# A change to a kernel

A Trainium2 kernel in Tile. Each change is traced through the code before it is run; then its result is given, and at the end why.

## The inputs

From the reference program:

~~~python
D_MODEL = 1024
BATCH = 1
SEQ = 256
DEPTH = 2
MLA_HEADS = 8
QK_NOPE = 64
QK_ROPE = 32
V_HEAD = 64
Q_LORA = 256
KV_LORA = 256
ROPE_THETA = 10000.0
ATTN_BLOCK = 128
SC_GROUPS = 8
SC_WIDTH = 512
SC_K = 3
CF_GROUPS = 8
CF_WIDTH = 512
CF_K = 31
GM_GROUPS = 4
GM_WIDTH = 512
GM_CHUNK = 128
N_BRANCH = 4
FFN_HIDDEN = -(-8 * D_MODEL // (3 * 256)) * 256
N_IN = Q_LORA + KV_LORA + QK_ROPE + 3 * SC_WIDTH + 2 * CF_WIDTH + 2 * GM_WIDTH + N_BRANCH * D_MODEL
EPS = 1e-6
kernel_name = "hybrid_gated_parallel_encoder"
_drawn_inputs = setup_inputs
def setup_inputs(seed: int = 0) -> dict:
    key = jax.random.key(seed)
    ks = iter(jax.random.split(key, 40))
    def nrm(shape, scale):
        return jax.random.normal(next(ks), shape, jnp.float32) * scale
    def gain(shape):
        return 1.0 + nrm(shape, 0.05)
    L, D = DEPTH, D_MODEL
    x = jax.random.normal(next(ks), (BATCH, SEQ, D), jnp.float32)
    offs = jax.random.randint(next(ks), (BATCH, 1), 0, SEQ, dtype=jnp.int32)
    positions = jnp.arange(SEQ, dtype=jnp.int32)[None, :] + offs
    return {
        "x": x,
        "positions": positions,
        "norm_mix_pre": gain((L, D)),
        "w_in": nrm((L, D, N_IN), D ** -0.5),
        "mla_q_norm": gain((L, Q_LORA)),
        "w_uq": nrm((L, Q_LORA, MLA_HEADS * (QK_NOPE + QK_ROPE)), Q_LORA ** -0.5),
        "mla_kv_norm": gain((L, KV_LORA)),
        "w_ukv": nrm((L, KV_LORA, MLA_HEADS * (QK_NOPE + V_HEAD)), KV_LORA ** -0.5),
        "w_o_mla": nrm((L, MLA_HEADS * V_HEAD, D), (MLA_HEADS * V_HEAD) ** -0.5),
        "sc_conv_w": nrm((L, SC_K, SC_WIDTH), SC_K ** -0.5),
        "w_o_sc": nrm((L, SC_WIDTH, D), SC_WIDTH ** -0.5),
        "cf_conv_w": nrm((L, CF_K, CF_WIDTH), CF_K ** -0.5),
        "cf_conv_b": nrm((L, CF_WIDTH), 0.02),
        "cf_ln_g": gain((L, CF_WIDTH)),
        "cf_ln_b": nrm((L, CF_WIDTH), 0.02),
        "w_o_cf": nrm((L, CF_WIDTH, D), CF_WIDTH ** -0.5),
        "gm_ln_g": gain((L, GM_WIDTH)),
        "gm_ln_b": nrm((L, GM_WIDTH), 0.02),
        "gm_ws": nrm((L, GM_GROUPS, GM_CHUNK, GM_CHUNK), GM_CHUNK ** -0.5),
        "gm_bs": 1.0 + nrm((L, GM_GROUPS, GM_CHUNK), 0.02),
        "w_o_gm": nrm((L, GM_WIDTH, D), GM_WIDTH ** -0.5),
        "gate_b": nrm((L, N_BRANCH, D), 0.02),
        "w_out": nrm((L, D, D), D ** -0.5),
        "norm_mix_post": gain((L, D)),
        "norm_ffn_pre": gain((L, D)),
        "w_ffn_in": nrm((L, D, 2 * FFN_HIDDEN), D ** -0.5),
        "w_ffn_out": nrm((L, FFN_HIDDEN, D), FFN_HIDDEN ** -0.5),
        "norm_ffn_post": gain((L, D)),
    }
def setup_inputs(seed=0):
    import zlib
    import numpy as np
    out = dict(_drawn_inputs(seed))
    spreads = {}
    factors = {'mla_q_norm': 8.0,
     'mla_kv_norm': 7.617,
     'cf_conv_b': 3.09,
     'cf_ln_b': 5.963,
     'gm_ln_b': 5.527,
     'gm_bs': 5.712,
     'gate_b': 5.902,
     'cf_ln_g': 3.222,
     'gm_ln_g': 3.612}
    for name, (base, spread) in spreads.items():
        noise = np.random.default_rng([zlib.crc32(name.encode()), seed]).standard_normal(out[name].shape)
        drawn = base * np.exp(spread * noise) if base else spread * noise
        out[name] = __import__('jax').numpy.asarray(drawn.astype(out[name].dtype))
    for name, factor in factors.items():
        out[name] = (out[name] * factor).astype(out[name].dtype)
    return out
~~~

## The kernel

This version passes the check below. Parts that the changes do not touch are left out, as marked.

~~~python
# ... lines 1 to 6 stand in the diff
from concourse import mybir
from concourse.masks import make_identity
from concourse._compat import with_exitstack
F32 = mybir.dt.float32
F32R = mybir.dt.float32r
I32 = mybir.dt.int32
# ... lines 13 to 15 left out
P = 128
L = 2
D = 1024
S = 256
T = S // P
# ... lines 21 to 25 left out
CFK = 31
CPAD = CFK // 2
FH = 2816
EPS = 1e-6
NCOL = 148
UW = 2048
FIRST = 544
# ... lines 33 to 35 left out
BRANCHES = (("sc", 1), ("gm", 3), ("mla", 0), ("cf", 2))
def unit_list():
    u = []
    def add(src, r0, r1, cols):
        u.append((src, r0, r1, cols))
# ... lines 41 to 48 left out
    for j in range(2):
        add("w_in", 0, D, slice(O_GMU + 256 * j, O_GMU + 256 * (j + 1)))
    add("w_uq", 0, 256, slice(0, 768))
    add("w_ukv", 0, 256, slice(0, 1024))
    for j in range(2):
        for o in (O_SCC, O_SCX):
            add("w_in", 0, D, slice(o + 256 * j, o + 256 * (j + 1)))
    for j in range(2):
        add("w_in", 0, D, slice(O_SCB + 256 * j, O_SCB + 256 * (j + 1)))
    for b, gi in BRANCHES:
        for n in range(2):
            o = O_GATE + gi * D + 512 * n
            for r0 in (0, 512):
                add("w_in", r0, r0 + 512, slice(o, o + 512))
            add("w_o_" + b, 0, 512, slice(512 * n, 512 * (n + 1)))
    for n in range(2):
        for r0 in (0, 512):
            add("w_out", r0, r0 + 512, slice(512 * n, 512 * (n + 1)))
    for o in (0, FH):
        for r0 in (0, 512):
            add("w_ffn_in", r0, r0 + 512, slice(o, o + 512))
    for j in range(1, FH // 512):
        for o in (0, FH):
            for r0 in (0, 512):
                add("w_ffn_in", r0, r0 + 512, slice(o + 512 * j, o + 512 * (j + 1)))
    for r0 in (0, 512):
        add("w_ffn_in", r0, r0 + 512, [o + c for o in (0, FH) for c in range(FH // 512 * 512, FH)])
    for j in range(FH // 256):
        add("w_ffn_out", 256 * j, 256 * (j + 1), slice(0, D))
    return u
def unit_width(u):
    _, r0, r1, cols = u
    n = len(cols) if isinstance(cols, list) else cols.stop - cols.start
    return (r1 - r0) // P * n
# ... lines 83 to 105 stand in the diff
        return f"{s}_{cnt[0]}"
    def slot(dt=F32, s="s"):
        return sb.tile([P, 512], dt, tag="s", name=nm(s), bufs=B_SLOT)
    def big(s="h"):
# ... lines 110 to 121 stand in the diff
    for w in widths:
        offs.append(offs[-1] + w)
    NU = len(units)
    class Weights:
# ... lines 126 to 132 stand in the diff
            t = sb.tile([P, UW], F32, tag="raw", name=nm("raw"), bufs=B_RAW)
            o = (l * offs[-1] + offs[u]) * P
            src = wts[o : o + w * P].rearrange("(p w) -> p w", w=w)
            step = FIRST if i == 0 else w
# ... lines 137 to 142 stand in the diff
            lo = sb.tile([P, UW], F32R, tag="lo", name=nm("lo"), bufs=B_HI)
            raw = self.raw.pop(i)
            step = FIRST if i == 0 else 1024
# ... lines 146 to 161 stand in the diff
            self.n += 1
            drain(self.splits.pop(i))
            w = widths[i % NU]
            return tuple(a[:, :w].rearrange("p (k n) -> p k n", n=n) for a in self.parts.pop(i))
        def free(self, n=1):
            self.nf += n
            self.fill()
    W = Weights()
    def split(hi, lo, src):
        act.copy(hi, src)
# ... lines 172 to 187 stand in the diff
    act.activation(warm, mhalf, AF.Gelu_apprx_tanh)
    def rstd_of(r, ms, eps=EPS):
        pool.tensor_scalar(r, ms, eps, None, op0=ALU.add)
        pool.tensor_tensor(r, r, mhalf[:, : ms.shape[-1]], op=ALU.pow)
    x = cp.tile([P, T, D], F32, name="x")
    def gain(l, i):
        g = sb.tile([P, D], F32, tag="gain", name=nm("gain"), bufs=B_GAIN)
        load(g, rows[l : l + 1, i * D : (i + 1) * D].partition_broadcast(P))
        return g
    def brow(l, i):
        g = slot(s="brow")
        o = 4 * D + 512 * i
        load(g, rows[l : l + 1, o : o + 512].partition_broadcast(P))
        return g
    def gate_row(l, gi, n):
        g = slot(s="brow")
        o = 4 * D + 4 * 512 + D * gi + 512 * n
        load(g, rows[l : l + 1, o : o + 512].partition_broadcast(P))
        return g
    load(x[:, 0, :], x_in[0:P, :])
    g_pre = gain(0, 0)
    for _ in range(2):
        W.load(W.nd)
        W.nd += 1
    load(x[:, 1, :], x_in[P : 2 * P, :])
    for _ in range(2):
        W.load(W.nd)
        W.nd += 1
    qk0 = brow(0, 0)
    ident = cp.tile([P, P], F32, name="ident")
    make_identity(nc, ident)
    colt = cp.tile([P, L, NCOL], F32, name="colt")
# ... lines 220 to 237 stand in the diff
        dve.tensor_scalar(n, n, magic, None, op0=ALU.subtract)
# ... lines 239 to 251 stand in the diff
    def pre_norm(t, g):
        h = big()
        ss = small(1)
        r = small(1)
        act.activation(h, x[:, t, :], AF.Square, scale=D ** -0.5, accum_out=ss)
        rstd_of(r, ss)
        for j in range(2):
            c = slice(512 * j, 512 * (j + 1))
# ... lines 260 to 270 stand in the diff
        ss = small(2)
        s1 = small(1)
        r = small(1)
        for j in range(2):
            c = slice(512 * j, 512 * (j + 1))
            sq = slot(s="sq")
            act.activation(sq, banks[j], AF.Square, scale=D ** -0.5, accum_out=ss[:, j : j + 1])
            if j == 0:
                pool.tensor_scalar(s1, ss[:, 0:1], EPS, None, op0=ALU.add)
            dve.tensor_tensor(y[:, c], banks[j], g[:, c], op=ALU.mult)
        rstd_of(r, ss[:, 1:2], s1)
        for j in range(2):
            c = slice(512 * j, 512 * (j + 1))
            dve.scalar_tensor_tensor(x[:, t, c], y[:, c], r, x[:, t, c], op0=ALU.mult, op1=ALU.add)
            if store:
                nc.sync.dma_start(out[t * P : (t + 1) * P, c], x[:, t, c])
    pre = {}
    def ht(t, k):
        return hth[:, t, k, :], htl[:, t, k, :]
    def b_unit():
        wh, wl = W.use(256)
        b = bank()
        for f in range(2):
            c = slice(f * P, (f + 1) * P)
            o = b[:, f * S : (f + 1) * S].rearrange("p (t n) -> p t n", n=P)
# ... lines 296 to 328 stand in the diff
        cw = hcol[:, l, 0:124].rearrange("p (f k) -> p f k", k=CFK)
        cfb = colt[:, l, 124:128]
        cfg_, cfbb = colt[:, l, 128:132], colt[:, l, 132:136]
        scw = colt[:, l, 136:148].rearrange("p (f k) -> p f k", k=3)
        ops = {}
        qc = [slot(F32R, "cth") for _ in range(2)]
        ql = [slot(F32R, "ctl") for _ in range(2)]
        vn = []
        krs = []
        def mla_pre(t, b0, b1):
            ss = small(2)
            r = small(2)
            cn = slot(s="cn")
            kr = small(DR, "kr")
            for j, b in enumerate((b0, b1)):
                act.activation(cn[:, 256 * j : 256 * (j + 1)], b[:, :256], AF.Square, scale=1.0 / 16, accum_out=ss[:, j : j + 1])
                act.copy(kr[:, 16 * j : 16 * (j + 1)], b[:, 256:272])
            rstd_of(r, ss)
            for j, b in enumerate((b0, b1)):
                c = slice(256 * j, 256 * (j + 1))
                dve.scalar_tensor_tensor(cn[:, c], b[:, :256], r[:, j : j + 1], norm_qk[:, c], op0=ALU.mult, op1=ALU.mult)
# ... lines 350 to 361 stand in the diff
            r = small(1)
            dve.bn_stats(st, src)
            dve.bn_aggr(mv, st)
            rstd_of(r, mv[:, 1:2])
            return mv, r
        def gm_pre(t, b):
# ... lines 368 to 370 left out
            dve.scalar_tensor_tensor(gv, gv, mv[:, 0:1], gm[0], op0=ALU.subtract, op1=ALU.mult)
            dve.scalar_tensor_tensor(gv, gv, r, gm[1], op0=ALU.mult, op1=ALU.add)
            vn.append(gv)
        ua, uv = [], []
        norm_qk = brow(l, 0) if l else qk0
        gm = []
        def gm_rows():
            gm.extend(brow(l, i) for i in (1, 2, 3))
            gm.append(slot(s="wst"))
            load(gm[3], wst[l])
        trs = []
        def compressed(t):
            drain(pre[t])
            bs = [bank(), bank()]
            for k in range(KD):
                lh, ll = ht(t, k)
                if t == 0 and k % 3 == 0:
                    ua.append(W.use(544))
                wh, wl = ua[k // 3]
                for n in range(2):
                    o, c = bs[n][:, :272], slice(272 * n, 272 * (n + 1))
# ... lines 392 to 401 stand in the diff
                if t == 0:
                    uv.append(W.use(512))
                group(b, [ht(t, 4 * u + k) + (uv[u][0][:, k, :], uv[u][1][:, k, :]) for k in range(4)], u == 0, u == 1)
                if t == T - 1:
                    W.free()
            gm_pre(t, b)
        steps = [(compressed, t) for t in range(T)] + [(gated, t) for t in range(T)]
        if l == 0:
            first()
# ... lines 411 to 426 stand in the diff
            b = b_unit()
            th = slot(s="th")
            act.activation(th, b, AF.Tanh, scale=0.5)
            b = b_unit()
            dve.scalar_tensor_tensor(zc[j], th, 1.0, b, op0=ALU.add, op1=ALU.mult)
        def split_op(name, j, src):
            hi, lo = slot(F32R, name + "h"), slot(F32R, name + "l")
            split(hi, lo, src)
# ... lines 435 to 445 stand in the diff
                    continue
                a, e = max(0, CPAD - k), min(S, S + CPAD - k)
                for j in range(2):
# ... lines 449 to 463 stand in the diff
                mv, r = layer_stats(b)
# ... lines 465 to 481 stand in the diff
            u = slot(s="gu")
            act.activation(u, b, AF.Gelu_apprx_tanh)
            ug.append(u)
# ... lines 485 to 496 stand in the diff
                for t in range(T):
                    tt = slice(t * P, (t + 1) * P)
# ... lines 499 to 506 stand in the diff
        qs, kss, vs = [], [], []
        def q3(a):
            return a[:, :384].rearrange("p (h d) -> p h d", d=DQ)
        def rope(dst1, dst2, r1, r2, c, s):
            n = 1
            for d in r1.shape[1:]:
# ... lines 513 to 515 left out
            if len(r1.shape) == 3:
                tv = [a.rearrange("p (h d) -> p h d", d=16) for a in tv]
            dve.tensor_tensor(tv[0], r1, c, op=ALU.mult)
            dve.tensor_tensor(tv[1], r2, s, op=ALU.mult)
            dve.tensor_tensor(tv[2], r2, c, op=ALU.mult)
            dve.tensor_tensor(tv[3], r1, s, op=ALU.mult)
            dve.tensor_tensor(dst1, tv[0], tv[1], op=ALU.subtract)
            dve.tensor_tensor(dst2, tv[2], tv[3], op=ALU.add)
        def ct(j, t, k):
            c = slice(t * P, (t + 1) * P)
            return ft2(qc[j])[:, k, c], ft2(ql[j])[:, k, c]
        for t in range(T):
            q = []
            for n in range(2):
# ... lines 530 to 534 left out
                q.append(qq)
            qs.append(q)
        W.free()
        ukh, ukl = W.use(1024)
        for t in range(T):
            ks = [slot(s="k") for _ in range(2)]
# ... lines 541 to 548 left out
            kss.append(ks)
            vs.append(v)
        W.free()
# ... lines 552 to 596 stand in the diff
                p = slot(s="p")
                for j in range(2):
                    act.activation(p[:, S * j : S * (j + 1)], b[:, S * j : S * (j + 1)], AF.Exp, bias=mx[:, j : j + 1], scale=scale, accum_out=sums[t][:, 2 * hp + j : 2 * hp + j + 1])
# ... lines 600 to 605 stand in the diff
                act.copy(pt, b)
                pts[t, hp] = pt
            def values(t, hp):
# ... lines 609 to 621 stand in the diff
                    o = slot(s="o")
                    dve.tensor_tensor(o.rearrange("p (h d) -> p h d", d=DN), av.rearrange("p (h d) -> p h d", d=DN), rs.rearrange("p (h o) -> p h o", o=1).broadcast_to([P, H, DN]), op=ALU.mult)
# ... lines 624 to 629 stand in the diff
                        c = slice(t * P, (t + 1) * P)
# ... lines 631 to 646 stand in the diff
            b = b_unit()
            c = slot(s="scc")
# ... lines 649 to 651 left out
            dve.tensor_tensor(z, c, b, op=ALU.mult)
            y = slot(s="scy")
            for f in range(2):
                ff = 2 * j + f
                yf = ft2(y)[:, f, :]
                zf = ft2(z)[:, f, :]
                act.activation(yf, zf, AF.Copy, scale=scw[:, ff, 1:2])
                for k, a, e in ((0, 1, S), (2, 0, S - 1)):
                    dve.scalar_tensor_tensor(yf[:, a:e], zf[:, a + k - 1 : e + k - 1], scw[:, ff, k : k + 1], yf[:, a:e], op0=ALU.mult, op1=ALU.add)
            ysc.append(y)
        for j in range(2):
            b = b_unit()
            o = slot(s="sco")
            dve.tensor_tensor(o, b, ysc[j], op=ALU.mult)
            split_op("sc", j, o)
        g_post = gain(l, 1)
        ms = {(t, n): slot(s="m") for n in range(2) for t in range(T)}
# ... lines 669 to 674 stand in the diff
            for j in range(2):
                hi, lo = ft2(mh[2 * n + j])[:, :, tt], ft2(ml[2 * n + j])[:, :, tt]
# ... lines 677 to 683 stand in the diff
            for n in range(2):
                gb = gate_row(l, gi, n)
                bs = [bank() for _ in range(T)]
                for u in range(2):
                    wh, wl = W.use(512)
                    for t in range(T):
                        group(bs[t], [ht(t, 4 * u + k) + (wh[:, k, :], wl[:, k, :]) for k in range(4)], u == 0, u == 1)
                    W.free()
                gts = []
                for t in range(T):
                    gt = slot(s="gt")
                    dve.tensor_tensor(gt, bs[t], gb, op=ALU.add)
                    act.activation(gt, gt, AF.Tanh, scale=0.5)
                    gts.append(gt)
                if n == 0 and name in side:
                    drain(side[name])
                wh, wl = W.use(512)
                op = ops[name]
                for t in range(T):
# ... lines 703 to 705 left out
                    m = ms[t, n]
                    if bi == 0:
                        dve.scalar_tensor_tensor(m, gts[t], 1.0, b, op0=ALU.add, op1=ALU.mult)
                    else:
# ... lines 710 to 716 stand in the diff
        for t in range(T):
            tt = slice(t * P, (t + 1) * P)
            bs = [bank() for _ in range(2)]
            for u in range(2):
                drain(turns[t, u])
                for n in range(2):
                    wh, wl = wo[2 * n + u]
                    group(bs[n], [(ft2(mh[2 * u + k // 2])[:, k % 2, tt], ft2(ml[2 * u + k // 2])[:, k % 2, tt], wh[:, k, :], wl[:, k, :]) for k in range(4)], u == 0, u == 1)
# ... lines 725 to 740 stand in the diff
            fl.extend(ls)
            return hs, ls
        hs, ls = hidden(2)
        wf = [W.use(512) for _ in range(4)]
        for t in range(T):
            drain(pre[t])
            bs = []
            for n in range(2):
                b = bank()
                for u in range(2):
                    wh, wl = wf[2 * n + u]
                    group(b, [ht(t, 4 * u + k) + (wh[:, k, :], wl[:, k, :]) for k in range(4)], u == 0, u == 1)
                    if t == T - 1:
                        W.free()
                bs.append(b)
# ... lines 756 to 762 stand in the diff
                for t in range(T):
                    group(bs[t], [ht(t, 4 * u + k) + (wh[:, k, :], wl[:, k, :]) for k in range(4)], u == 0, u == 1)
                W.free()
        for j in range(1, FH // 512):
            bs = [bank() for _ in range(T)]
            both(bs)
            f = [slot(s="f") for _ in range(T)]
            for t in range(T):
                act.activation(f[t], bs[t], AF.Silu)
            bs = [bank() for _ in range(T)]
            both(bs)
# ... lines 774 to 780 stand in the diff
        for t in range(T):
# ... lines 782 to 788 stand in the diff
        TAIL = 4
        acc = [[(bank if t == 0 else sbank)("acc") for _ in range(2)] for t in range(T)]
        def ffn_out(t, j, w, ns=(0, 1)):
            tt = slice(t * P, (t + 1) * P)
            for k in range(2):
                lh, ll = ft2(fh[j])[:, k, tt], ft2(fl[j])[:, k, tt]
                st, sp = (j == 0 and k == 0), (j == NF - 1 and k == 1)
                for n in ns:
                    c = slice(512 * n, 512 * (n + 1))
                    o = acc[t][n]
# ... lines 799 to 805 stand in the diff
                drain(fts[2 * (j // 2) + t])
                ffn_out(t, j, w)
            W.free()
        for g in fts:
            drain(g)
        wt = [W.use(D) for _ in range(TAIL)]
        for t in range(T):
            for n in range(2):
                for j in range(TAIL):
                    ffn_out(t, NF - TAIL + j, wt[j], (n,))
                    if t == T - 1 and n == 1:
# ... lines 817 to 833 stand in the diff
    import concourse.bacc as _bacc
    import concourse.tile as _tile
    from concourse import mybir as _mybir
    from concourse.bass_utils import run_bass_kernel_spmd as _run
    a = {k: np.asarray(v) for k, v in inputs.items()}
    src = dict(a)
    def load(dst, src):
        nc.sync.dma_start(dst, src)
    units = unit_list()
    parts = []
    for l in range(L):
        for name, r0, r1, cols in units:
            w = src[name][l][r0:r1, cols]
            parts.append(w.reshape(-1, P, w.shape[1]).transpose(1, 0, 2).reshape(-1))
    wts = np.concatenate(parts)
# ... lines 849 to 851 left out
    for l in range(L):
        cl.append(a["cf_conv_w"][l].reshape(CFK, 4, P).transpose(2, 1, 0).reshape(P, -1))
        cl.append(colmajor(a["cf_conv_b"][l]))
        cl.append(colmajor(a["cf_ln_g"][l]))
        cl.append(colmajor(a["cf_ln_b"][l]))
        cl.append(a["sc_conv_w"][l].reshape(3, 4, P).transpose(2, 1, 0).reshape(P, -1))
    rows = [
        np.concatenate([a["norm_mix_pre"][l], a["norm_mix_post"][l], a["norm_ffn_pre"][l], a["norm_ffn_post"][l],
                        a["mla_q_norm"][l], a["mla_kv_norm"][l], a["gm_ln_g"][l], a["gm_ln_b"][l], a["gm_bs"][l].reshape(-1), a["gate_b"][l].reshape(-1)])
        for l in range(L)
    ]
    inv = np.float32(10000.0) ** (-np.arange(0, DR, 2, dtype=np.float32) / np.float32(DR))
    host = {
        "wts": wts,
        "x": a["x"].reshape(S, D),
# ... lines 867 to 873 left out
    arrays, args = {}, []
    for name, v in host.items():
        v = np.ascontiguousarray(v)
        arrays[f"in_{name}_dram"] = v
        args.append(nc.dram_tensor(f"in_{name}_dram", v.shape, _mybir.dt.from_np(v.dtype), kind="ExternalInput").ap())
# ... lines 879 to 883 left out
~~~

## The check

Each version is built for the chip and then run in the instruction-level simulator with its race detector on. The run must end, and the outputs must be finite and agree with the reference within bounds. A version can fail by a data race, a semaphore race, a deadlock, NaN or inf, wrong values, a read of memory that it has not written, or a refusal by the build. The simulator fills memory that was never written with NaN and refuses most reads of bytes that still belong to an earlier tile. Tile gives a tile its slot at its first write; tiles of one tag take their slots in the order in which the code first writes them, while other ready work may be reordered; a deadlock over slots is found when the kernel is built.

## Change 1, to the kernel above

~~~diff
--- before.py
+++ after.py
@@ -1,6 +1,5 @@
-import heapq
 import math
-from contextlib import ExitStack, contextmanager
+from contextlib import ExitStack
 import numpy as np
 import concourse.bass as bass
 import concourse.tile as tile
@@ -83,23 +82,67 @@
 @with_exitstack
 def hybrid_encoder(ctx: ExitStack, tc: tile.TileContext, wts, x_in, pos, invf, cols, rows, wst, out):
     nc = tc.nc
-    act, dve, pool, pe = nc.scalar, nc.vector, nc.gpsimd, nc.tensor
+    clock = [0.7]
+    at = {"ACT": 0.7, "DVE": 0.7, "POOL": 0.7, "DMA": 1.5}
+    done, last = {}, {}
+    def isap(v):
+        return hasattr(v, "tensor") and hasattr(v, "shape")
+    def width(a):
+        n = 1
+        for d in a.shape[1:]:
+            n *= d
+        return n
+    def cost_act(op, outs, ins):
+        return width(outs[0]) / 1200.0 + 0.195 + 0.05 * (len(ins) > 1) + 0.19 * (len(outs) > 1)
+    def cost_dve(op, outs, ins):
+        sb = all(a.space == bass.MemoryType.SB for a in ins)
+        n = max(width(a) for a in (*outs, *ins[:1]))
+        if op in ("tensor_copy", "tensor_scalar") and sb:
+            n /= 2
+        return n / 960.0 + 0.16 + 0.05 * (op == "scalar_tensor_tensor")
+    def cost_pool(op, outs, ins):
+        return 0.57 if op == "tensor_tensor" else 0.28
+    class Engine:
+        def __init__(self, eng, key, cost):
+            self.eng, self.key, self.cost = eng, key, cost
+        def __getattr__(self, op):
+            f = getattr(self.eng, op)
+            def run(*a, **k):
+                args = list(a) + list(k.values())
+                aps = [v for v in args if isap(v)]
+                outs = [k.get("out", aps[0])] + [k[n] for n in ("accum_out",) if n in k]
+                ins = [v for v in aps if not any(v is o for o in outs)]
+                t = max([at[self.key], clock[0]] + [done.get(v.name, 0.0) for v in ins] + [last.get(v.name, 0.0) for v in outs])
+                at[self.key] = t = t + self.cost(op, outs, ins)
+                for v in outs:
+                    done[v.name] = max(done.get(v.name, 0.0), t + 0.08)
+                for v in aps:
+                    last[v.name] = max(last.get(v.name, 0.0), t)
+                return f(*a, **k)
+            return run
+    class Tensor:
+        def step(self, out, ins, us):
+            t = max([clock[0]] + [done.get(v.name, 0.0) for v in ins] + [done.get((out.name, "free"), 0.0)])
+            clock[0] = t + us
+            done[out.name] = last[out.name] = t + us + 0.18
+            for v in ins:
+                last[v.name] = max(last.get(v.name, 0.0), t + us)
+        def matmul(self, out, lhsT, rhs, **k):
+            n = width(out)
+            self.step(out, (lhsT, rhs), n / 2400.0 + 0.0133 if rhs.dtype == F32R else n / 600.0 + 0.006 if n > 64 else 0.14)
+            nc.tensor.matmul(out, lhsT, rhs, **k)
+        def transpose(self, out, in_, identity):
+            self.step(out, (in_,), 0.109)
+            nc.tensor.transpose(out=out, in_=in_, identity=identity)
+    act, dve, pool, pe = Engine(nc.scalar, "ACT", cost_act), Engine(nc.vector, "DVE", cost_dve), Engine(nc.gpsimd, "POOL", cost_pool), Tensor()
     cp = ctx.enter_context(tc.tile_pool(name="cp", bufs=1))
     sb = ctx.enter_context(tc.tile_pool(name="sb", bufs=1))
     ps = ctx.enter_context(tc.tile_pool(name="ps", bufs=1, space=bass.MemoryType.PSUM))
     B_RAW, B_HI, B_SLOT, B_BIG, B_GAIN = 4, 5, 25, 2, 2
-    LAG = 1.0
-    LATE, PACE = 100, 2.0
     WARM = 34
-    P1 = 3.0
-    TRS = 7.0
-    GMS = 12.0
-    STEP = 9.0
-    APART = 1.5
-    ROPE = 14.0
-    NORM = 8.0
-    TURN = 2.5
-    MTURN = 2.5
+    STEP = 7.0
+    SLACK = 0.8
+    NEAR = 1
     cnt = [0]
     def nm(s):
         cnt[0] += 1
@@ -110,12 +153,24 @@
         return sb.tile([P, D], F32, tag="big", name=nm(s), bufs=B_BIG)
     def small(n, s="c"):
         return sb.tile([P, n], F32, tag=f"c{n}", name=nm(s), bufs=8 if n < 8 else 4)
+    rings = {"pb": [], "psd": []}
+    def psum(tag, s):
+        b = ps.tile([P, 512], F32, tag=tag, name=nm(s), bufs=4)
+        ring = rings[tag]
+        n = b[:, 0:1].name
+        if len(ring) == 4:
+            done[n, "free"] = last.get(ring.pop(0), 0.0) + 0.05
+        ring.append(n)
+        return b
     def bank(s="pb"):
-        return ps.tile([P, 512], F32, tag="pb", name=nm(s), bufs=4)
+        return psum("pb", s)
     def sbank(s="psd"):
-        return ps.tile([P, 512], F32, tag="psd", name=nm(s), bufs=4)
+        return psum("psd", s)
     def load(dst, src):
         nc.sync.dma_start(dst, src)
+        n = 4.0 * width(dst) * dst.shape[0]
+        at["DMA"] = max(at["DMA"], clock[0] + 1.0, last.get(dst.name, 0.0)) + n / 350e3
+        done[dst.name] = at["DMA"] + 2.0
     units = unit_list()
     widths = [unit_width(u) for u in units]
     offs = [0]
@@ -126,7 +181,7 @@
         def __init__(self):
             self.nd = self.ns = self.n = self.nf = 0
             self.splits = {}
-            self.raw, self.parts = {}, {}
+            self.raw, self.parts, self.read = {}, {}, {}
         def load(self, i):
             l, u = divmod(i, NU)
             w = widths[u]
@@ -137,6 +192,8 @@
             for c in range(0, w, step):
                 load(t[:, c : c + step], src[:, c : c + step])
             self.raw[i] = t
+            if i >= B_RAW and i - B_RAW not in self.read:
+                done[t[:, 0:1].name] = 1e9
         def split(self, i):
             w = widths[i % NU]
             h = sb.tile([P, UW], F32R, tag="hi", name=nm("hi"), bufs=B_HI)
@@ -146,16 +203,22 @@
             self.parts[i] = (h, lo)
             spans = [(c, min(w, c + step)) for c in range(0, w, step)]
             for c, e in spans:
+                yield need("ACT", raw)
                 act.copy(h[:, c:e], raw[:, c:e])
             for c, e in spans:
-                yield LAG
+                yield need("DVE", h)
                 dve.tensor_tensor(lo[:, c:e], raw[:, c:e], h[:, c:e], op=ALU.subtract)
-        def fill(self, apart=0.0):
+            self.read[i] = at["DVE"]
+            if i + B_RAW in self.raw:
+                at["DMA"] = max(at["DMA"], at["DVE"] + 0.5) + w * P * 4 / 350e3
+                done[self.raw[i + B_RAW][:, 0:1].name] = at["DMA"] + 2.0
+        def fill(self):
             while self.ns < min(self.nf + B_HI, L * NU):
                 while self.nd < min(self.ns + B_RAW, L * NU):
                     self.load(self.nd)
                     self.nd += 1
-                self.splits[self.ns] = start(self.split(self.ns), apart * self.ns)
+                i = self.ns
+                self.splits[i] = start(self.split(i), lambda i=i: 0 if i <= self.n + NEAR else 2)
                 self.ns += 1
         def use(self, n):
             i = self.n
@@ -172,16 +235,14 @@
         dve.tensor_tensor(lo, src, hi, op=ALU.subtract)
     def group(o, terms, first=True, last=True):
         n = len(terms)
-        cost = 3 * o.shape[-1] / 2370.0 if len(o.shape) == 2 else 3 * S / 2370.0
         for i, (lh, ll, rh, rl) in enumerate(terms):
             pe.matmul(o, lh, rh, start=(first and i == 0), stop=False)
             pe.matmul(o, lh, rl, start=False, stop=False)
             pe.matmul(o, ll, rh, start=False, stop=(last and i == n - 1))
-            tick(cost)
+            poll()
     def transposes(o, ins, rows_out=P):
         for j, a in enumerate(ins):
             pe.transpose(out=o[:rows_out, j * P : (j + 1) * P], in_=a, identity=ident)
-            clock[0] += 0.11
     mhalf = cp.tile([P, 2], F32, name="mhalf")
     pool.memset(mhalf, -0.5)
     warm = cp.tile([P, 2], F32, name="warm")
@@ -220,18 +281,22 @@
     hcol = cp.tile([P, L, 124], F32, name="hcol")
     cos = cp.tile([P, T, 16], F32, name="cos")
     sin = cp.tile([P, T, 16], F32, name="sin")
+    pii = sb.tile([P, T], I32, tag="pii", name="pii")
+    fr = small(16, "fr")
+    def tables():
+        load(colt, cols.rearrange("p (l n) -> p l n", n=NCOL))
+        for t in range(T):
+            load(pii[:, t : t + 1], pos[0, t * P : (t + 1) * P].rearrange("(p o) -> p o", o=1))
+        load(fr, invf)
     def rope_tables():
         pi = small(T, "pi")
-        pii = sb.tile([P, T], I32, tag="pii", name="pii")
-        for t in range(T):
-            load(pii[:, t : t + 1], pos[0, t * P : (t + 1) * P].rearrange("(p o) -> p o", o=1))
+        yield need("DVE", pii, fr)
         dve.tensor_copy(pi, pii)
-        fr = small(16, "fr")
-        load(fr, invf)
         ang = small(T * 16, "ang")
         n = small(T * 16, "n")
         for t in range(T):
             dve.tensor_scalar(ang[:, t * 16 : (t + 1) * 16], fr, pi[:, t : t + 1], None, op0=ALU.mult)
+        yield need("DVE", ang)
         magic = 12582912.0
         dve.tensor_scalar(n, ang, float(np.float32(1.0 / (2 * math.pi))), None, op0=ALU.mult)
         dve.tensor_scalar(n, n, magic, None, op0=ALU.add)
@@ -239,13 +304,17 @@
         c1 = 6.28125
         c2 = math.floor((2 * math.pi - c1) * 2**20) / 2**20
         c3 = 2 * math.pi - c1 - c2
+        yield need("DVE", n)
         for c in (c1, c2, c3):
             dve.scalar_tensor_tensor(ang, n, -c, ang, op0=ALU.mult, op1=ALU.add)
         lim = 3.1415925
         dve.tensor_scalar(ang, ang, lim, -lim, op0=ALU.min, op1=ALU.max)
+        yield need("ACT", ang)
         act.activation(sin.rearrange("p t f -> p (t f)"), ang, AF.Sin)
+        yield need("DVE", ang)
         dve.scalar_tensor_tensor(n, ang, -1.0, ang, op0=ALU.mult, op1=ALU.max)
         dve.tensor_scalar(n, n, -1.0, math.pi / 2, op0=ALU.mult, op1=ALU.add)
+        yield need("ACT", n)
         act.activation(cos.rearrange("p t f -> p (t f)"), n, AF.Sin)
     hth = cp.tile([P, T, KD, P], F32R, name="hth")
     htl = cp.tile([P, T, KD, P], F32R, name="htl")
@@ -260,11 +329,11 @@
             dve.scalar_tensor_tensor(h[:, c], x[:, t, c], r, g[:, c], op0=ALU.mult, op1=ALU.mult)
         def turn():
             for j in range(2):
+                yield need("PE", h)
                 b = sbank()
                 transposes(b, [h[:, 512 * j + P * k : 512 * j + P * (k + 1)] for k in range(4)])
                 bv = b.rearrange("p (k n) -> p k n", n=P)
                 split(hth[:, t, 4 * j : 4 * j + 4, :], htl[:, t, 4 * j : 4 * j + 4, :], bv)
-            yield None
         return turn()
     def post_norm(t, banks, g, store=False):
         y = big()
@@ -296,33 +365,44 @@
             group(o, [(wh[:, k, c], wl[:, k, c], hth[:, :, k, :], htl[:, :, k, :]) for k in range(KD)])
         W.free()
         return b
-    @contextmanager
-    def later(n):
-        at = tc.cur_priority
-        tc.cur_priority = at + n
-        yield
-        tc.cur_priority = at
-    clock = [0.0]
     waiting = []
-    def start(g, after=0.0):
-        heapq.heappush(waiting, (clock[0] + after, nm("g"), g))
+    order = [0]
+    def need(eng, *aps, after=0.0):
+        return clock[0] + after, eng, tuple(a[:, 0:1] if not isap(a) else a for a in aps)
+    def start(g, rank=0):
+        order[0] += 1
+        waiting.append([rank, order[0], g, (0.0, None, ())])
         return g
-    def tick(us):
-        clock[0] += us
-        while waiting and waiting[0][0] <= clock[0]:
-            due, _, g = heapq.heappop(waiting)
-            after = next(g, None)
-            if after is not None:
-                heapq.heappush(waiting, (max(due + after, clock[0] + min(after, 0.3)), nm("g"), g))
+    def ready(w):
+        due, eng, aps = w[3]
+        if due > clock[0]:
+            return False
+        t = max([0.0] + [done.get(a.name, 0.0) for a in aps])
+        if eng is None:
+            return True
+        if eng == "PE":
+            ring = rings["psd"]
+            return t <= clock[0] and (len(ring) < 4 or last.get(ring[0], 0.0) <= clock[0])
+        return at[eng] <= clock[0] + SLACK and t <= max(at[eng], clock[0]) + SLACK
+    def poll():
+        moved = True
+        while moved:
+            moved = False
+            for w in sorted(waiting, key=lambda w: (w[0]() if callable(w[0]) else w[0], w[1])):
+                if ready(w):
+                    w[3] = next(w[2], None)
+                    if w[3] is None:
+                        waiting.remove(w)
+                    moved = True
+                    break
     def drain(g):
-        for i, w in enumerate(waiting):
+        for w in waiting:
             if w[2] is g:
-                waiting.pop(i)
-                heapq.heapify(waiting)
+                waiting.remove(w)
                 for _ in g:
                     pass
                 return
-    rope_done = [False]
+    rope_done = []
     def ft2(t):
         return t.rearrange("p (f n) -> p f n", f=2)
     def layer(l):
@@ -350,12 +430,12 @@
             krs.append(kr)
             return cn
         def mla_tr(t, cn):
+            yield need("PE", cn)
             b = sbank()
             transposes(b, [cn[:, P * k : P * (k + 1)] for k in range(4)])
             for j in range(2):
                 o = slice(t * P, (t + 1) * P)
                 split(ft2(qc[j])[:, :, o], ft2(ql[j])[:, :, o], b[:, 256 * j : 256 * (j + 1)].rearrange("p (f n) -> p f n", f=2))
-            yield None
         def layer_stats(src):
             st = small(6, "st")
             mv = small(2, "mv")
@@ -392,10 +472,10 @@
                     pe.matmul(o, lh, wh[:, k % 3, c], start=(k == 0), stop=False)
                     pe.matmul(o, lh, wl[:, k % 3, c], start=False, stop=False)
                     pe.matmul(o, ll, wh[:, k % 3, c], start=False, stop=(k == KD - 1))
-                    tick(0.35)
+                    poll()
                 if t == T - 1 and (k % 3 == 2 or k == KD - 1):
                     W.free()
-            trs.append(start(mla_tr(t, mla_pre(t, *bs)), TRS))
+            trs.append(start(mla_tr(t, mla_pre(t, *bs))))
         def gated(t):
             b = bank()
             for u in range(2):
@@ -411,16 +491,15 @@
             for f, t in steps:
                 if f is gated and t == 0:
                     gm_rows()
+                    tables()
                 f(t)
         else:
             gm_rows()
             for f, t in steps[::2] + steps[1::2]:
                 f(t)
-        if not rope_done[0]:
-            rope_done[0] = True
-            rope_tables()
-            load(colt, cols.rearrange("p (l n) -> p l n", n=NCOL))
+        if not rope_done:
             dve.tensor_scalar(hcol, colt[:, :, 0:124], 0.5, None, op0=ALU.mult)
+            rope_done.append(start(rope_tables(), 1))
         zc = [slot(s="zc") for _ in range(2)]
         yc = [slot(s="yc") for _ in range(2)]
         for j in range(2):
@@ -435,11 +514,11 @@
             ops[name][j] = (ft2(hi), ft2(lo))
         def cf_gen():
             ops["cf"] = [None, None]
-            n = 0
             for j in range(2):
                 y = ft2(yc[j])
                 for f in range(2):
                     ff = 2 * j + f
+                    yield need("ACT", zc[j])
                     act.activation(y[:, f, :], ft2(zc[j])[:, f, :], AF.Identity, bias=cfb[:, ff : ff + 1], scale=cw[:, ff, CPAD : CPAD + 1])
             for k in range(CFK):
                 if k == CPAD:
@@ -449,15 +528,12 @@
                     y = ft2(yc[j])
                     for f in range(2):
                         ff = 2 * j + f
-                        with later(LATE):
-                            dve.scalar_tensor_tensor(y[:, f, a:e], ft2(zc[j])[:, f, a + k - CPAD : e + k - CPAD], cw[:, ff, k : k + 1], y[:, f, a:e], op0=ALU.mult, op1=ALU.add)
-                        n += 1
-                        if n % 2 == 0:
-                            yield PACE
+                        yield need("DVE", yc[j])
+                        dve.scalar_tensor_tensor(y[:, f, a:e], ft2(zc[j])[:, f, a + k - CPAD : e + k - CPAD], cw[:, ff, k : k + 1], y[:, f, a:e], op0=ALU.mult, op1=ALU.add)
             so = [slot(s="cfo") for _ in range(2)]
             xns = []
             for t in range(T):
-                yield 2.0
+                yield need("PE", *yc)
                 tt = slice(t * P, (t + 1) * P)
                 b = sbank()
                 transposes(b, [ft2(yc[f // 2])[:, f % 2, tt] for f in range(4)])
@@ -465,17 +541,17 @@
                 xn = slot(s="xn")
                 dve.tensor_scalar(xn, b, mv[:, 0:1], r, op0=ALU.subtract, op1=ALU.mult)
                 xns.append(xn)
-            yield 3.0
             for t in range(T):
+                yield need("PE", xns[t])
                 tt = slice(t * P, (t + 1) * P)
                 b = sbank()
                 transposes(b, [xns[t][:, P * f : P * (f + 1)] for f in range(4)])
                 for f in range(4):
                     act.activation(ft2(so[f // 2])[:, f % 2, tt], b[:, P * f : P * (f + 1)], AF.Silu, bias=cfbb[:, f : f + 1], scale=cfg_[:, f : f + 1])
-                yield 2.0
             for j in range(2):
+                yield need("ACT", so[j])
                 split_op("cf", j, so[j])
-        g_cf = start(cf_gen(), 1.0)
+        g_cf = start(cf_gen(), 3)
         ug = []
         for j in range(2):
             b = b_unit()
@@ -485,12 +561,12 @@
         def gm_gen():
             ops["gm"] = [None, None]
             for j in range(2):
+                yield need("PE", *vn, gm[3])
                 b = sbank()
                 for gi in range(2):
                     g = 2 * j + gi
                     for t in range(T):
                         o = gi * S + t * P
-                        clock[0] += 0.21
                         pe.matmul(b[:, o : o + P], vn[t][:, g * P : (g + 1) * P], gm[3][:, g * P : (g + 1) * P], start=True, stop=True)
                 y = slot(s="gy")
                 bsb = gm[2][:, 256 * j : 256 * (j + 1)].rearrange("p (g n) -> p g n", g=2)
@@ -499,8 +575,7 @@
                     dve.tensor_tensor(ft2(y)[:, :, tt], ft2(b)[:, :, tt], bsb, op=ALU.add)
                 dve.tensor_tensor(y, y, ug[j], op=ALU.mult)
                 split_op("gm", j, y)
-                yield 3.0
-        g_gm = start(gm_gen(), GMS)
+        g_gm = start(gm_gen())
         for g in trs:
             drain(g)
         uqh, uql = W.use(768)
@@ -552,45 +627,47 @@
         def mla_gen():
             ops["mla"] = [None, None]
             scale = DQ ** -0.5
+            drain(rope_done[0])
             for t in range(T):
                 kr = krs[t]
                 cb = cos[:, t : t + 1, :].broadcast_to([P, 4, 16])
                 sb_ = sin[:, t : t + 1, :].broadcast_to([P, 4, 16])
                 for n in range(2):
+                    yield need("DVE", qs[t][n])
                     q = q3(qs[t][n])
                     rope(q[:, :, 64:80], q[:, :, 80:96], q[:, :, 64:80], q[:, :, 80:96], cb, sb_)
+                yield need("DVE", kss[t][1])
                 kk = small(DR, "kk")
                 rope(kk[:, 0:16], kk[:, 16:32], kr[:, 0:16], kr[:, 16:32], cos[:, t, :], sin[:, t, :])
                 for n in range(2):
                     dve.tensor_copy(q3(kss[t][n])[:, :, 64:96], kk.rearrange("p (o d) -> p o d", o=1).broadcast_to([P, 4, DR]))
-            yield ROPE
             kT = []
             for hp in range(4):
+                yield need("PE", kss[0][hp // 2], kss[1][hp // 2])
                 b = sbank()
                 transposes(b, [q3(kss[t][hp // 2])[:, 2 * (hp % 2) + j, :] for j in range(2) for t in range(T)], DQ)
                 s = slot(s="kT")
                 act.copy(s[:DQ, :], b[:DQ, :])
                 kT.append(s[:DQ, :].rearrange("p (h n) -> p h n", h=2))
-                yield 1.5
             qT = {}
             for t in range(T):
                 for hh in range(2):
+                    yield need("PE", qs[t][hh])
                     b = sbank()
                     transposes(b, [q3(qs[t][hh])[:, j, :] for j in range(4)], DQ)
                     s = slot(s="qT")
                     act.copy(s[:DQ, :], b[:DQ, :])
                     for j in range(4):
                         qT[t, 4 * hh + j] = s[:DQ, P * j : P * (j + 1)]
-                    yield 1.5
             oT = [[slot(F32R, "oth") for _ in range(2)], [slot(F32R, "otl") for _ in range(2)]]
             sums, avs, pts, outs = {}, {}, {}, {}
             def scores(t, hp):
                 if hp == 0:
                     sums[t] = small(H, "sums")
+                yield need("PE", qT[t, 2 * hp], kT[hp])
                 b = sbank()
                 for j in range(2):
                     pe.matmul(b[:, S * j : S * (j + 1)], qT[t, 2 * hp + j], kT[hp][:, j, :], start=True, stop=True)
-                    clock[0] += 0.44
                 mx = small(2, "mx")
                 dve.reduce_max(mx, ft2(b), axis=AX.X, negate=True)
                 pool.tensor_scalar(mx, mx, scale, None, op0=ALU.mult)
@@ -600,6 +677,7 @@
                 pts[t, hp] = p
             def turn(t, hp):
                 p = pts[t, hp]
+                yield need("PE", p)
                 b = sbank()
                 transposes(b, [p[:, P * i : P * (i + 1)] for i in range(4)])
                 pt = slot(s="pt")
@@ -609,13 +687,13 @@
                 if hp == 0:
                     avs[t] = sbank("av")
                 av, pt = avs[t], pts[t, hp]
+                yield need("PE", pt)
                 for j in range(2):
                     h = 2 * hp + j
                     for kc in range(T):
                         i = 2 * j + kc
                         pe.matmul(av[:, DN * h : DN * (h + 1)], pt[:, P * i : P * (i + 1)], vs[kc][:, DN * h : DN * (h + 1)], start=(kc == 0), stop=(kc == T - 1))
-                        clock[0] += 0.06
-                        yield 0.3
+                    yield need("PE")
                 if hp == 3:
                     rs = small(H, "rs")
                     dve.reciprocal(rs, sums[t])
@@ -624,6 +702,7 @@
                     outs[t] = o
             def finish(t, hp):
                 if hp == 3:
+                    yield need("PE", outs[t])
                     b = sbank()
                     transposes(b, [outs[t][:, P * i : P * (i + 1)] for i in range(4)])
                     for j in range(2):
@@ -631,16 +710,14 @@
                         split(ft2(oT[0][j])[:, :, c], ft2(oT[1][j])[:, :, c], b[:, 256 * j : 256 * (j + 1)].rearrange("p (f n) -> p f n", f=2))
             steps = [(t, hp) for t in range(T) for hp in range(4)]
             for i in range(len(steps) + 3):
-                spent = 0.0
+                begun = clock[0]
                 for d, f in ((3, finish), (2, values), (1, turn), (0, scores)):
                     if 0 <= i - d < len(steps):
-                        for after in f(*steps[i - d]) or ():
-                            spent += after
-                            yield after
-                yield STEP - spent
+                        yield from f(*steps[i - d])
+                yield need(None, after=max(0.0, begun + STEP - clock[0]))
             for j in range(2):
                 ops["mla"][j] = (ft2(oT[0][j]), ft2(oT[1][j]))
-        g_mla = start(mla_gen(), 1.0)
+        g_mla = start(mla_gen(), 1)
         ops["sc"] = [None, None]
         ysc = []
         for j in range(2):
@@ -669,6 +746,7 @@
         mh = [slot(F32R, "mh") for _ in range(4)]
         ml = [slot(F32R, "ml") for _ in range(4)]
         def m_turn(t, n):
+            yield need("PE", ms[t, n])
             tt = slice(t * P, (t + 1) * P)
             b = sbank()
             transposes(b, [ms[t, n][:, P * i : P * (i + 1)] for i in range(4)])
@@ -677,7 +755,6 @@
                 src = b[:, 256 * j : 256 * (j + 1)].rearrange("p (f n) -> p f n", f=2)
                 act.mul(hi, src, 0.5)
                 dve.scalar_tensor_tensor(lo, src, 0.5, hi, op0=ALU.mult, op1=ALU.subtract)
-            yield None
         side = {"gm": g_gm, "mla": g_mla, "cf": g_cf}
         turns = {}
         for bi, (name, gi) in enumerate(BRANCHES):
@@ -710,7 +787,7 @@
                         dve.scalar_tensor_tensor(gts[t], gts[t], 1.0, b, op0=ALU.add, op1=ALU.mult)
                         dve.tensor_tensor(m, m, gts[t], op=ALU.add)
                     if bi == 3:
-                        turns[t, n] = start(m_turn(t, n), MTURN)
+                        turns[t, n] = start(m_turn(t, n))
                 W.free()
         g_ffn = gain(l, 2)
         wo = [W.use(512) for _ in range(4)]
@@ -725,16 +802,16 @@
                     if t == T - 1 and u == 1:
                         W.free(2)
             post_norm(t, bs, g_post)
-            pre[t] = start(pre_norm(t, g_ffn), NORM)
+            pre[t] = start(pre_norm(t, g_ffn))
         fh, fl, fts = [], [], []
         def f_turn(t, f, hs, ls):
             tt = slice(t * P, (t + 1) * P)
             n = 2 * len(hs)
+            yield need("PE", f)
             b = sbank()
             transposes(b, [f[:, P * i : P * (i + 1)] for i in range(n)])
             for j in range(len(hs)):
                 split(ft2(hs[j])[:, :, tt], ft2(ls[j])[:, :, tt], b[:, 256 * j : 256 * (j + 1)].rearrange("p (f n) -> p f n", f=2))
-            yield None
         def hidden(n):
             hs, ls = [slot(F32R, "fh") for _ in range(n)], [slot(F32R, "fl") for _ in range(n)]
             fh.extend(hs)
@@ -756,7 +833,7 @@
             f = slot(s="f")
             act.activation(f, bs[0], AF.Silu)
             dve.tensor_tensor(f, f, bs[1], op=ALU.mult)
-            fts.append(start(f_turn(t, f, hs, ls), TURN))
+            fts.append(start(f_turn(t, f, hs, ls)))
         def both(bs):
             for u in range(2):
                 wh, wl = W.use(512)
@@ -774,7 +851,7 @@
             hs, ls = hidden(2)
             for t in range(T):
                 dve.tensor_tensor(f[t], f[t], bs[t], op=ALU.mult)
-                fts.append(start(f_turn(t, f[t], hs, ls), TURN))
+                fts.append(start(f_turn(t, f[t], hs, ls)))
         bs = [bank() for _ in range(T)]
         both(bs)
         hs, ls = hidden(1)
@@ -782,7 +859,7 @@
             f = slot(s="f")
             act.activation(f[:, :256], bs[t][:, :256], AF.Silu)
             dve.tensor_tensor(f[:, :256], f[:, :256], bs[t][:, 256:], op=ALU.mult)
-            fts.append(start(f_turn(t, f, hs, ls), TURN))
+            fts.append(start(f_turn(t, f, hs, ls)))
         g_post = gain(l, 3)
         g_next = gain(l + 1, 0) if l + 1 < L else None
         NF = FH // 256
@@ -799,7 +876,7 @@
                     pe.matmul(o, lh, w[0][:, k, c], start=st, stop=False)
                     pe.matmul(o, lh, w[1][:, k, c], start=False, stop=False)
                     pe.matmul(o, ll, w[0][:, k, c], start=False, stop=sp)
-                    tick(0.65)
+                    poll()
         for j in range(NF - TAIL):
             w = W.use(D)
             for t in range(T):
@@ -817,17 +894,17 @@
                         W.free()
             post_norm(t, acc[t], g_post, g_next is None)
             if g_next is not None:
-                pre[t] = start(pre_norm(t, g_next), NORM)
+                pre[t] = start(pre_norm(t, g_next))
     wb = bank("warm")
     for _ in range(WARM):
         pe.transpose(out=wb[:, :P], in_=ident, identity=ident)
     def first():
         pre[0] = start(pre_norm(0, g_pre))
-        W.fill(APART)
+        W.fill()
         drain(W.splits[0])
         drain(pre[0])
         drain(W.splits[1])
-        pre[1] = start(pre_norm(1, g_pre), P1)
+        pre[1] = start(pre_norm(1, g_pre))
     for l in range(L):
         layer(l)
 def kernel(**inputs):
~~~

### Trace

1. Diff, in order.
 - Head: `heapq` and `contextmanager` go. `Engine` and `Tensor` wrappers with `clock`, `at`, `done`, `last` appear; pacing constants give way to `STEP = 7.0`, `SLACK`, `NEAR`. `B_SLOT` stays 25.
 - `bank`/`sbank` go through `psum`: tags `pb` and `psd`, 4 buffers each as before.
 - `Weights`: `read` and rank lambdas; `split` yields `need(...)`; tags `raw` (4), `hi` and `lo` (5).
 - `group`: `poll()` replaces `tick`; `transposes` only loses `clock[0] += 0.11`.
 - Rope: `pii`, `fr` allocated earlier, loads moved to `tables()`; `rope_tables` becomes a generator.
 - `waiting`, `start`, `poll`, `drain` rewritten; `later` removed.
 - Generators `turn`, `mla_tr`, `cf_gen`, `gm_gen`, `mla_gen`, `m_turn`, `f_turn` yield readiness instead of delays.

2. Wrapper operands. `run` calls `f(*a, **k)` with the arguments unchanged, so no access pattern, engine or dtype changes. `Tensor.matmul` forwards `start`/`stop`; `transpose` forwards its three operands. The model only reads attributes such as `name`, `shape`, `space` and `dtype`. Does `aps[0]` fail for a raw tile, as in `pool.memset(mhalf, -0.5)`? It needs `isap(mhalf)` true, that is, a tile with `tensor` and `shape`. `need` also carries a fallback, `a[:, 0:1] if not isap(a)`. The printed lines do not define the tile class, so this stays a small residual.

3. `poll`. It sorts `waiting`, advances the first ready generator, and restarts. Can it re-enter? Generators call `pe.matmul` and `transposes`, not `group`, so no generator calls `poll`. `mla_gen` calls `drain(rope_done[0])` from inside `next`; this removes another entry while `poll` iterates over a sorted copy, then `break` follows. `waiting.remove(w)` compares lists, and the unique `order` number separates entries. Closed.

4. Rope data. `tables()` runs in layer 0 when `f is gated and t == 0`: it writes `colt`, `pii`, `fr`. Later `dve.tensor_scalar(hcol, colt[:, :, 0:124], ...)` reads `colt`, after its write in program order. `rope_tables` reads `pii`, `fr` after that. `cos` and `sin` are first read in `mla_gen`, which begins with `drain(rope_done[0])`. In layer 1 that generator is no longer waiting and `drain` falls through. No read of unwritten bytes.

5. Small tags. `ang`, `n` and both `kr` share `c32` with 4 buffers: `kr0`, `kr1`, `ang`, `n`. `kk` is first written after the drain, when `ang` and `n` have all their readers emitted, and after `kr` fed the four products of `rope`. `fr` is alone in `c16`, which has 4 buffers, and its last reader precedes the drain's end. Closed.

6. Weights. First trip: units 0 to 3 are loaded, `fill` starts splits 0 to 4, and each load satisfies `nd < ns + B_RAW`. Raw 4 is loaded while split 0 may be unemitted, so `done` becomes 1e9. Could `act.copy` on it push `at["ACT"]` to 1e9? `use` drains splits in order; finishing split 0 resets raw 4's time before `use(4)`. The same holds for unit j and split j-4 in the middle and at the end. `hi` has 5 buffers and `ns < nf + B_HI` keeps at most 5 unfreed.

7. Consumers. Does every consumer still force its producer? `drain(self.splits.pop(i))` in `use`; `drain(pre[t])`; `drain(g)` over `trs`; `drain(side[name])` before `ops[name]`; `drain(turns[t, u])`; `drain(fts[...])`. All remain. A late readiness model therefore cannot lose a write.

8. PSUM groups. In `values`, the `kc` pair for one head now has no yield between `start=(kc == 0)` and its stop, and other heads use disjoint columns. The Trainium skill says a flagged first matmul clears bits over the bank × quadrants, not data; a finished head keeps its data and the next one overwrites its own columns. Within a pair nothing else writes that bank. Closed.

9. `psd` slots. `av` is held across several steps while other generators take one bank and evacuate it before their next yield. One or two held plus transient ones stays within 4. The two `acc` banks for t = 1 leave 2 for `f_turn`, as before.

10. `big` has 2 buffers: `y0`, `h0`, `y1`, `h1`. `y1` follows the release of `y0`, `h1` that of `y1`, and `h0` waits for its turn, drained in `compressed` or the FFN. Closed.

11. Tag `s`, 25 buffers. Can the greedy order exceed it? Near the q/kv projections: `cth`/`ctl` 4, `zc`/`yc` 4, `k` 4, and at most 4 q and 2 v if those come from this tag, give 18. `gm_gen` has rank 0 and waits only for `vn`, `gm[3]` and a `psd` bank, so it can run at the first polls of the q projection, leaving its 4 outputs: 22. Had it waited to the end, `vn`, `gm` rows and `ug` add 6: 24.

12. Middle of the layer. In branch sc, n = 1: sc operands 4, gm operands 4, `ms` 2, gate row and `gt` up to 3, `kT` 4 or 2, `qT` 4 to 1, `p`/`pt` 2, `oth`/`otl` 0 or 4, cf 2 to 5, and 2 v if those come from this tag. That reaches 25 or more if `finish(0, 3)` falls there, at i = 6, at least 42 us after the first score. The old pacing, 9 us per step, gives the same kind of sum: gm 4, `ms` 4, gate 3, `kT` 2, `qT` 1, outputs 4, `p`/`pt` 2, cf 4, or 24, and 26 if 2 v come from this tag, yet passes.

13. Correction to step 12: the sum counts in emission order, while ready work, such as the in-place conv operations that release `zc`, may move forward, so a sum of 25 or more is not proof of a cycle. The allocation of q and v is in left-out lines. The overlap is therefore a real risk, not a shown failure.

14. Weighing. Data order is kept by Tile and every consumer drains its producer, so races, NaN and wrong values have no printed path. The riskiest new access is the rope tables read from a generator, closed by `drain(rope_done[0])`. The leading alternative is a slot deadlock in tag `s` from the faster attention schedule, which the printed lines leave open; then the wrapper's tile test. The forecast is a pass with that reservation.

Verdict before the run: it passes the check (chance of passing: 64 in 100).

### Result

The version deadlocked.

~~~text
DeadlockException: Deadlock detected!
Tile raw_49_337 (needed by I-338, InstDMACopy from kernel.py::170) is waiting for a slot of tag 'raw' of pool 'sb' (bufs=4); all of that tag's slots are held by raw_17_149, raw_18_151, raw_19_153, raw_45_303.
If the tiles on a line above must be live at the same time, raise bufs= for their tag or give some of them another tag.
  line 957, in kernel: with _tile.TileContext(nc) as tc, tc.manual_schedule(engines={_mybir.EngineType.PE, _mybir.EngineType.SP, _mybir.EngineType.Activation, _mybir.EngineType.DVE, _mybir.EngineType.Pool}):
~~~

## Trying a fix

Counting the printed `nm` calls, raw_17, raw_18, raw_19 and raw_45 are units 5 to 8, and raw_49 is unit 9. The schedule is manual. The second `W.free()` in `compressed(1)` makes `fill` issue unit 9's load, although split 5 only waits in `waiting`. `gm_rows()` and `tables()` then queue their loads behind it. `gm_pre(0)` on DVE needs `gm[0]`; if `poll` puts it before split 5's subtraction, the load waits for that subtraction, which stands behind `gm_pre`. The change's readiness yields in `split` removed the timed emission. The repair must issue a raw load only after the split that frees its slot. Loading at the end of `split` covers every unit, keeps readiness pacing, and retires the `1e9` stand-in, which stayed whenever split i + 4 had already popped its raw tile.

~~~diff
--- before.py
+++ after.py
@@ -193,8 +193,8 @@
                 load(t[:, c : c + step], src[:, c : c + step])
             self.raw[i] = t
-            if i >= B_RAW and i - B_RAW not in self.read:
-                done[t[:, 0:1].name] = 1e9
         def split(self, i):
             w = widths[i % NU]
+            while i not in self.raw:
+                yield need(None, after=0.1)
             h = sb.tile([P, UW], F32R, tag="hi", name=nm("hi"), bufs=B_HI)
             lo = sb.tile([P, UW], F32R, tag="lo", name=nm("lo"), bufs=B_HI)
@@ -210,12 +210,10 @@
                 dve.tensor_tensor(lo[:, c:e], raw[:, c:e], h[:, c:e], op=ALU.subtract)
             self.read[i] = at["DVE"]
-            if i + B_RAW in self.raw:
-                at["DMA"] = max(at["DMA"], at["DVE"] + 0.5) + w * P * 4 / 350e3
-                done[self.raw[i + B_RAW][:, 0:1].name] = at["DMA"] + 2.0
+            while self.nd < L * NU and self.nd - B_RAW in self.read:
+                at["DMA"] = max(at["DMA"], at["DVE"] + 0.5)
+                self.load(self.nd)
+                self.nd += 1
         def fill(self):
             while self.ns < min(self.nf + B_HI, L * NU):
-                while self.nd < min(self.ns + B_RAW, L * NU):
-                    self.load(self.nd)
-                    self.nd += 1
                 i = self.ns
                 self.splits[i] = start(self.split(i), lambda i=i: 0 if i <= self.n + NEAR else 2)
~~~

Unit i + 4 is now loaded only after split i is emitted, so no raw load can block the queue for a later instruction. `use` drains splits in order, so unit n is always loaded when split n is drained, and the new wait loop ends. At most 4 raw and 5 hi tiles stay live. The open risk is tag `s` with 25 slots: greedy attention work may overrun it, a fault the first deadlock would have hidden. Chance of passing: 57 in 100.

The patched version passed the check.

The patched version was not run on a chip; its pass confirms that a raw load issued after the split that frees its slot removes the deadlock. The run does not single out `gm_pre(0)` as the blocking reader, and it tests neither the wait loop nor the removed `1e9` lines alone. The patch cures the fault. It gives up queueing a raw load ahead of the split that frees its slot. That order is enough but is not a must, since the kernel before the change also loaded ahead and passed. A raw load can also still hold back the loads behind it until the readers of its slot have run; the patch only keeps its own wait from being part of a cycle. The reservation about tag `s` did not come true.

## Why change 1 failed

The deciding rule is that, where `manual_schedule` names its engine, a DMA which reuses a slot holds back everything behind it on its queue until the slot's last reader has run. That reader must therefore not stand, on its own engine, behind work that needs one of the loads held back. The rule follows from the message: its `manual_schedule` names all five engines, so queue order is taken to follow code order.

Before the change, `fill` loaded ahead too, but `split` emitted its copies at its first resume and each subtract after a further `LAG`, 1.0 us of modelled time, with no data estimate to wait for.

On a chip. The build stops while the instructions are being ordered, so no program exists and nothing reaches a chip.

The trace in hindsight. Step 6 met the place and closed it wrongly. It wrote that "Raw 4 is loaded while split 0 may be unemitted", then asked only whether the 1e9 estimate spoils `at["ACT"]`. The estimate is no dependence; the slot is one. It also took `nd < ns + B_RAW` for a bound, although `ns` counts queued splits, not emitted ones. Following a later load and the reader of its slot, with the `gm_rows()` loads behind the one and `gm_pre` ahead of the other, would have shown the cycle.

Step 7 checked that each consumer forces its producer, and never the reverse: that a slot's readers are emitted before the load that reuses it. Step 13 leaned on ready work moving forward, which the check allows in general but the `manual_schedule` in the message makes doubtful here.

Steps 11 to 14 put the slot risk in tag `s` and kept the wrapper's tile test as a second doubt. The message reports neither, and the patched version passes with both left as they were.

To carry over. When a change makes a slot's readers wait on a readiness estimate, check for each load that reuses a slot whether the previous tile's last reader is emitted earlier in the code. Where it is not, see whether any load queued behind that one is needed, directly or through other work, by what stands ahead of that reader on its engine.
